# A change to a kernel

A Trainium2 kernel in raw Bass. Each change is traced through the code before it is run; then its result is given, and at the end why.

## The inputs

From the reference program:

~~~python
D_MODEL = 1024
BATCH = 1
SEQ = 256
DEPTH = 1
CTX_LEN = 256
GRID_W = 64
A_HEADS = 4
A_DK = 128
A_DV = 128
A_KW = A_HEADS * A_DK
A_VW = A_HEADS * A_DV
A_CHUNK = 64
B_GROUPS = 4
B_GW = 128
B_W = B_GROUPS * B_GW
B_CHUNK = 2 * GRID_W
D_FF = -(-8 * D_MODEL // (3 * 256)) * 256
N_MOD = 6
EPS = 1e-6
CTX_STATE_COLS = 2 * A_KW + A_VW
SPLIT_IDX = (A_KW, 2 * A_KW, 2 * A_KW + A_VW, 3 * A_KW + A_VW, 3 * A_KW + 2 * A_VW,
             3 * A_KW + 2 * A_VW + B_W, 3 * A_KW + 2 * A_VW + 2 * B_W,
             3 * A_KW + 2 * A_VW + 2 * B_W + D_MODEL)
IN_COLS = 3 * A_KW + 2 * A_VW + 2 * B_W + 2 * D_MODEL
DEPTH_2 = 2
N_MIXERS = 2
N_SB_LAYERS = (DEPTH_2 + 1) // 2
N_MLA_LAYERS = DEPTH_2 // 2
Q_BLOCK = 128
SB_HEADS = 16
SB_HEAD_DIM = D_MODEL // SB_HEADS
MLA_HEADS = 16
MLA_Q_LORA = 256
MLA_KV_LORA = 128
MLA_NOPE_DIM = 64
MLA_ROPE_DIM = 32
MLA_V_DIM = 64
ROPE_THETA = 10000.0
D_FF_2 = 2816
FFN_RESIDUAL_WEIGHT = 0.5
N_NORMS_PER_LAYER = 6
def setup_inputs(seed=0):
    out = dict(first_inputs(seed))
    for name, value in second_inputs(seed + 1).items():
        if name != "x":
            out[name + "_2"] = value
    return out
def setup_inputs(seed=0):
    import zlib
    import numpy as np
    out = dict(_drawn_inputs(seed))
    spreads = {}
    factors = {'ctx': 4.762,
     'c_ctx': 6.229,
     'b_mod': 3.159,
     'g_norm_a': 2.827,
     'ln_v_g': 5.714,
     'ln_v_b': 36.357,
     'b_s': 3.184,
     'mla_q_norm_2': 3.235}
    for name, (base, spread) in spreads.items():
        noise = np.random.default_rng([zlib.crc32(name.encode()), seed]).standard_normal(out[name].shape)
        drawn = base * np.exp(spread * noise) if base else spread * noise
        out[name] = __import__('jax').numpy.asarray(drawn.astype(out[name].dtype))
    for name, factor in factors.items():
        out[name] = (out[name] * factor).astype(out[name].dtype)
    return out
~~~

## The kernel

This version passes the check below. Parts that the changes do not touch are left out, as marked.

~~~python
from contextlib import ExitStack
import concourse.bass as bass
from concourse import mybir
F32 = mybir.dt.float32
F32R = mybir.dt.float32r
I32 = mybir.dt.int32
ALU = mybir.AluOpType
ACT = mybir.ActivationFunctionType
AX = mybir.AxisListType.X
P = 128
T = 256
D = 1024
# ... lines 13 to 17 left out
LAG = 4
UP = 44
FFN = {0: 0, 1: 1, 3: 2, 4: 3, 6: 4}
NEG = -1e30
MW = 448
PARTS = {"fg": 1, "iin": 4, "vin": 4, "up": 4, "sbv": 4, "mla": 4, "mod": 1, "down": 1, "wo": 1, "sbo": 1, "mlao": 1}
C_ID, C_ONE, C_TRI, C_NEG, C_INV, C_SGN, C_SEL, C_END = 0, 128, 256, 384, 512, 513, 514, 516
S_CC, S_BMOD, S_GMIX, S_GFFN, S_GFIN, S_GNA, S_LBG, S_NG2, S_QN, S_KVN, S_END = (
    0, 16, 64, 72, 80, 88, 89, 105, 201, 203, 204)
# ... lines 27 to 35 stand in the diff
    plan += [("wpa", i, 1024) for i in range(4)] + [("wpb", i, 1024) for i in range(4)]
    plan += [("wo", i, 1024) for i in range(8)]
    for v in range(7):
        if v == 2:
            plan += [("sbv", i, 1024) for i in range(8)]
            plan += [("sbqk", i, 1024) for i in range(16)]
            plan += [("sbo", i, 1024) for i in range(8)]
        elif v == 5:
            plan += [("mla", i, 2 * MW) for i in range(4)]
# ... lines 45 to 58 left out
    def at(self, kind, *of):
        return (self.sems[kind], self.value[kind, *of]) if self.known else (None, 0)
# ... lines 61 to 64 left out
class Ring:
    def __init__(self, tiles):
        self.tiles, self.place = tiles, {}
        self.restart()
    def restart(self):
        self.i, self.free, self.held = 0, {}, set()
    def take(self, name, free):
        n = len(self.tiles)
        while self.i % n in self.held:
            self.i += 1
        z, self.i = self.i % n, self.i + 1
        before = self.free.get(z)
        self.place[name], self.free[z] = z, free
        return self.tiles[z], before
    def hold(self, name):
        self.held.add(self.place[name])
    def release(self, name):
        self.held.remove(self.place[name])
    def of(self, name):
        return self.tiles[self.place.get(name, 0)]
# ... lines 85 to 93 left out
    def wait_ge(self, sem, value):
        if sem is not None and self.met.get(sem.num, 0) < value:
            self.met[sem.num] = value
            self.eng.wait_ge(sem, value)
def build(nc, a, out):
# ... lines 99 to 101 left out
    with ctx:
# ... lines 103 to 114 left out
        SILC = fixed("SILC", 256, shape=[P, 8, 32])
# ... lines 116 to 130 left out
        def tmp(name, kb, cols, n, dt=F32, shape=None):
            return Ring([at_(f"{name}{i}", shape or [P, cols], tmp_at + int(kb * 1024) + i * cols * 4, dt)
                         for i in range(n)])
        RB = [at_(f"RB{i}", [P, T], tmp_at + 1024 * i) for i in range(2)]
        TA = tmp("TA", 7, T, 2)
        SS = at_("SS", [P, 12, P], tmp_at)
        SL = tmp("SL", 0, T, 2)
        GG = tmp("GG", 2, T, 2)
        Y = tmp("Y", 4, 512, 2)
        PB = (base[0] + 31) // 32 * 32
        KB = 1024
        def ph(name, kb, shape, dt=F32):
            return at_(name, shape, PB + int(kb * KB), dt)
        BANK = Ring([ctx.enter_context(nc.psum_tensor(f"PS{i}", [P, 512], F32)) for i in range(8)])
# ... lines 145 to 147 left out
        NEGM = CST[:, C_NEG:C_NEG + 128]
        EPSV = VEC[:, 60:61]
        PIV = VEC[:, 61:62]
        VAC = VEC[:, 0:16].rearrange("p (k c) -> p k c", c=2)
        SSQ = [VEC[:, 16 + 4 * i:18 + 4 * i] for i in range(2)]
        RS = [VEC[:, 18 + 4 * i:20 + 4 * i] for i in range(2)]
        EPS4 = VEC[:, 62:63]
        RAW2 = [at_(f"RAW2_{i}", [P, 2048], slot_at + 8192 * i) for i in range(SLOTS)]
        FIRST = tuple(range(KD))
# ... lines 157 to 162 stand in the diff
        WST = ph("WST", 78, [P, 4, P])
        HH = ph("HH", 0, [P, KD, T], F32R)
        HL = ph("HL", 8, [P, KD, T], F32R)
        HCH = ph("HCH", 16, [P, KD, T], F32R)
        HCL = ph("HCL", 24, [P, KD, T], F32R)
        FX = ph("FX", 32, [P, 8, T])
        FC = ph("FC", 40, [P, 8, T])
        XF = ph("XF", 48, [P, KD, T])
        CT = ph("CT", 56, [P, 2, 1024])
        JK = ph("JK", 32, [P, 2, 1024])
        VTX = ph("VTX", 48, [P, 2, 512])
        VTC = ph("VTC", 52, [P, 2, 512])
        Q = ph("Q", 56, [P, 4, T])
        VB = ph("VB", 60, [P, 2, 512])
        S0 = ph("S0", 64, [P, 8, P])
        O = ph("O", 68, [P, 2, 512])
        OF = ph("OF", 92, [P, 4, T])
        OSQ = ph("OSQ", 56, [P, 2, 512])
        GA = ph("GA", 16, [P, 8, T])
# ... lines 182 to 188 stand in the diff
        PF = ph("PF", 20, [P, 4, T])
        DD = ph("DD", 24, [P, 4, T])
        RM = ph("RM", 28, [P, T])
        SC = ph("SC", 29.5, [P, 4, P])
        E0 = ph("E0", 80, [P, 4, T])
        E1 = ph("E1", 84, [P, 4, T])
        QI = ph("QI", 88, [P, 4, T])
        KI = ph("KI", 92, [P, 4, T])
        KT = ph("KT", 52, [P, 4, T])
# ... lines 198 to 210 left out
        XN = Ring([ph(f"XN{i}", 64 + 4 * i, [P, 1024]) for i in range(2)])
        TN = Ring([ph(f"TN{i}", 72 + 2 * i, [P, 512]) for i in range(2)])
# ... lines 213 to 220 left out
        QK = Ring([ph(f"QK{i}", 40 + 2 * i, [P, 2, T]) for i in range(2)])
        AB = Ring([ph(f"AB{i}", 60 + 1.5 * i, [P, 384]) for i in range(4)])
        LNB = Ring([ph(f"LNB{i}", 66 + 1.5 * i, [P, 384]) for i in range(4)])
        SPB = Ring([ph(f"SPB{i}", 72 + 1.5 * i, [P, 384]) for i in range(4)])
        AW = Ring([ph(f"AW{i}", 78 + 1.5 * i, [P, 384]) for i in range(4)])
        NU = ph("NU", 57, [P, 2, P], F32R)
        SPH = Ring([ph(f"SPH{i}", 44 + 1.5 * i, [P, 384], F32R) for i in range(4)])
        SPL = Ring([ph(f"SPL{i}", 50 + 1.5 * i, [P, 384], F32R) for i in range(4)])
# ... lines 229 to 242 left out
        PX = Ring([ph(f"PX{i}", 8 + 2 * i, [P, 512]) for i in range(4)])
        MOH = ph("MOH", 64, [P, 8, T], F32R)
        CH = ph("CH", 80, [P, 3, T], F32R)
        CL = ph("CL", 83, [P, 3, T], F32R)
        KR = ph("KR", 86, [P, T])
        MOL = ph("MOL", 80, [P, 8, T], F32R)
        PT = Ring([ph(f"PT{i}", 88 + 2 * i, [P, 512]) for i in range(3)])
        MX = Ring([ph(f"MX{i}", 94 + i / 32, [P, 4]) for i in range(6)])
        RD = Ring([ph(f"RD{i}", 94.25 + i / 32, [P, 4]) for i in range(4)])
# ... lines 252 to 258 stand in the diff
        LB = lambda i: LBV[:, 32 + i:33 + i]
        OMLB = lambda i: LBV[:, 40 + i:41 + i]
        L = lambda i: LBV[:, 8 * i:8 * i + 8]
        def two(t):
            return t.rearrange("p (a b) -> p a b", a=2)
        def four(t):
            return t.rearrange("p (a b) -> p a b", a=4)
        def c16(t):
            return t[:, :, :].rearrange("p h (n c) -> p (h n) c", c=64)
        def heads_of(va, h, n):
            return va[:, h, n * 520:(n + 1) * 520].rearrange("p (a b) -> p a b", b=65)[:, :, 0:64]
        def bc(v, n=64):
            return v.unsqueeze(2).to_broadcast([P, v.shape[1], n])
# ... lines 272 to 275 left out
        sig, at = V.sig, V.at
# ... lines 277 to 279 left out
        s_mod = {i: sem(f"s_mod{i}") for i in FIRST}
        s_const, s_ctx, s_xf, s_out = sem("s_const"), sem("s_ctx"), sem("s_xf"), sem("s_out")
        s_row, s_pos, s_x, s_ct = sem("s_row"), sem("s_pos"), sem("s_xrow"), sem("s_ctrow")
# ... lines 283 to 297 left out
        def bank(name, free):
            tile, before = BANK.take(name, free)
# ... lines 300 to 306 left out
        def pe_program(pe, e):
# ... lines 308 to 311 left out
            def pair(kind, i, name, free, xh, xl, ready):
                b, empty = bank(name, free)
# ... lines 314 to 324 left out
            def gate_step(src, k, *tiles):
                xh, xl, low = ((HH, HL, "hl"), (HCH, HCL, "hcl"))[src]
# ... lines 327 to 347 left out
            def values_part(kind, p, done, blocks):
                w, wl, split = weights(kind, p)
                pe.wait_ge(*split)
                for name, free, xh, xl, t in blocks:
                    if p == 0:
                        o_, empty = bank(name, free)
# ... lines 354 to 364 left out
            def turned_rows(out_, cols, c0, n):
                for z in range(n):
                    m = e.matmul(out_[:, z * P:(z + 1) * P], cols[:, c0 + z:c0 + z + 1].to_broadcast([P, P]), IDN,
# ... lines 368 to 374 left out
            rows = []
            def mr_kept(i):
                return at("act", "mr", i) if i in FIRST else at("mr", i)
            def mods_finish():
                while rows:
                    i = rows.pop(0)
                    b, empty = bank(("modt", i), ("mod", i))
                    pe.wait_ge(*mr_kept(i))
                    pe.wait_ge(*empty)
                    mr = MR.of(("mr", i))
                    if i // 4 in (2, 5):
                        m = e.matmul(b[:, 0:T], CST[:, C_SEL:C_SEL + 1].to_broadcast([P, P]), mr[:, :],
# ... lines 387 to 392 left out
            def mod_chunk(i, w, come):
# ... lines 394 to 396 left out
                for k in range(KD):
                    p0 = k % 4 * 32
                    m = e.matmul(b[p0:p0 + 32, 0:T], SILC[:, k, :], w[:, k * T:(k + 1) * T], start=(k < 4),
# ... lines 400 to 402 left out
                rows.append(i)
            def mod_first(i):
                mod_chunk(i, MC[i], (s_mod[i], 16))
            def mods(*chunks):
                for i in chunks:
                    j = chunk["mod", i]
                    mod_chunk(i, RAW2[slot[j]], (s_raw[slot[j]], 16 * (j // SLOTS + 1)))
                    used[j] = ("modp", i)
            def summed_rows(i, ring, n):
                b, empty = bank(("modt", i), ("mod", i))
                ma = ring.of(("ma", i))
                pe.wait_ge(*at("ma", i))
                pe.wait_ge(*empty)
                e.matmul(b[:, 0:n], ONE, ma[:, :, :] if n > T else ma[:, :], start=True,
                         stop=True).then_inc(*sig("modt", i))
            pe.wait_ge(*CONST)
            pe.wait_ge(*at("act", "silc"))
# ... lines 420 to 440 left out
            pe.wait_ge(*at("hcl", 7))
# ... lines 442 to 486 left out
            def gla_out(dr):
# ... lines 488 to 499 left out
                            e.matmul(b2[t][p0:p0 + 64, hs], SC[p0:p0 + 64, h, t * 64:t * 64 + 64],
                                     VTX[p0:p0 + 64, t, hs], start=True, stop=False, skip_group_check=True)
                        for p0 in (0, 64):
                            n = 2 * t + p0 // 64
                            z = n if dr == 0 else 3 - n
                            st = S0[:, 4 * dr + h, :] if z == 0 else SS[:, 3 * h + z - 1, :]
                            m = e.matmul(b2[t][p0:p0 + 64, hs], QI[:, h, n * 64:n * 64 + 64], st, start=False,
                                         stop=True, skip_group_check=True)
# ... lines 508 to 513 stand in the diff
                pe.wait_ge(*empty)
                for y in range(4):
                    m = e.transpose(b[:, y * P:(y + 1) * P], Pc[:, 2 * z + y // 2, (y % 2) * P:(y % 2 + 1) * P], IDN)
                m.then_inc(*sig("kc", z))
            vb_part(2)
            vb_part(3)
            for dr in range(2):
                b, empty = bank(("s0", dr), ("s0c", dr))
                pe.wait_ge(*at("kcc", 3))
                pe.wait_ge(*at("vc", 1, 1))
                pe.wait_ge(*empty)
                for h in range(4):
                    for t in range(2):
# ... lines 527 to 555 stand in the diff
                pe.wait_ge(*at("dve", "on o"))
                pe.wait_ge(*empty)
                for y in range(4):
# ... lines 559 to 565 stand in the diff
                b, empty = bank(("sg", g), ("sgd", g))
                pe.wait_ge(*at("dve", "lnv", 1, 2))
                pe.wait_ge(s_row, 64)
                pe.wait_ge(*empty)
                for n in range(2):
                    m = e.matmul(b[:, n * P:(n + 1) * P], GV[:, n, g * P:(g + 1) * P], WST[:, g, :],
                                 start=True, stop=True)
                m.then_inc(*sig("sg", g))
            plain("GB", 1, 19)
# ... lines 575 to 594 left out
            def turn(b, h, z):
                o_, empty = bank(("xt", b, h, z), ("tn", b, h, z) if b else ("tn1", h) if z else ("tn", 0, h, 1))
                src = XN.of(("x", h)) if b == 0 else X[:, h, :]
# ... lines 598 to 602 left out
            def wide(name, kind, i, h, free, lh, ll, first, last):
                w, wl, split = weights(kind, i)
                pe.wait_ge(*split)
                if first:
                    for n in range(2):
                        o_, empty = bank((*name, h, n), free(n))
# ... lines 609 to 615 left out
            def narrow(name, kind, i, h, free, first, last, n=512):
                w, wl, split = weights(kind, i)
                pe.wait_ge(*split)
                if first:
                    o_, empty = bank(name, free)
# ... lines 621 to 646 left out
            def out_step(name, kind, xh, xl, low, free):
                def step(p, h):
                    pe.wait_ge(*low(p, h))
                    m = wide((name,), kind, p, h, lambda n: free(h, n), xh[:, p, h * P:(h + 1) * P],
# ... lines 651 to 655 left out
            def ffn(v):
                def step(p, h):
# ... lines 658 to 673 left out
                    if v == 0 and h and 18 <= p < UP and p % 8 == 2:
                        summed_rows(LATE[(p - 18) // 8], TA, T)
# ... lines 676 to 695 left out
            def sb_back(h):
# ... lines 697 to 700 left out
                b, aw = BANK.of(("sbo", h // 2)), AW.of(("aw", h))
# ... lines 702 to 707 left out
            def sb_mid(h):
# ... lines 709 to 711 left out
                for z, ring in enumerate((SPH, SPL)):
                    sp = ring.of(("sp", h))
                    e.matmul(b[:, 0:384], NU[:, 0, :], sp[:, 0:384], start=False, stop=False, skip_group_check=True)
                    m = e.matmul(b[:, 128:256], NU[:, 1, :], sp[:, 256:384], start=False, stop=(z == 1),
                                 skip_group_check=True)
                m.then_inc(*sig("sbm", h))
            def sb_scores(h):
                p0, qk = 64 * (h % 2), QK.of(("qk", h // 2))
# ... lines 720 to 807 left out
            def scores(h, i):
# ... lines 809 to 822 left out
                e.matmul(masked, IDNR[:, :], NEGR[:, :].unsqueeze(1).to_broadcast([P, 2 if h else 4, P]), start=False,
                         stop=True, skip_group_check=True).then_inc(*sig("ms", h, i))
            def weights_turned(h, i):
                o_, empty = bank(("mt", h, i), ("pt", h, i))
                px = PX.of(("px", h, i))
# ... lines 828 to 832 left out
            def mixed(h, i):
# ... lines 834 to 837 left out
                o_, pt = BANK.of(("mo", h, g)), PT.of(("pt", h, i))
# ... lines 839 to 927 left out
        def act_program(ac, e):
            cursor = [0]
            def split(last):
                while cursor[0] <= min(last, len(plan) - 1):
                    j = cursor[0]
                    if plan[j][0] == "mod":
# ... lines 934 to 939 left out
            def split_to(kind, i):
                split(chunk[kind, i if kind == "mod" else 2 * i + 1] + 5)
            def rows_in(n):
                e.dma_start(GROW[n % 2][:, :], a["grow"][n:n + 1, :].to_broadcast([P, D])).then_inc(s_grow[n % 2], 16)
# ... lines 944 to 960 left out
            def mod_rows(i):
                mr, before = MR.take(("mr", i), ("modt", i))
# ... lines 963 to 969 left out
            e.activation(SILC[:, :, 0:2], c2, ACT.Silu).then_inc(*sig("act", "silc"))
# ... lines 971 to 992 left out
            for src, dst in enumerate((FX, FC)):
                for c in range(4):
                    ac.wait_ge(*at("fg", src, c))
                    e.activation(dst[:, 2 * c:2 * c + 2, :], two(BANK.of(("fg", src, c))[:, :]),
                                 ACT.Sigmoid).then_inc(*sig("fs", src, c))
                split(14 + src)
            split(chunk["iin", 3] + 5)
            for src, dst in enumerate((VTX, VTC)):
# ... lines 1001 to 1012 stand in the diff
                for r in ready:
                    ac.wait_ge(*r)
                e.activation(dst[:, 2 * c:2 * c + 2, :], two(BANK.of(("pl", nm, c))[:, :]),
                             ACT.Copy).then_inc(*sig("plc", nm, c))
                split_to("win", i)
            plain(Q, "Q", 0, 6)
            ac.wait_ge(*at("dve", "pcr", 3))
            e.activation(Pc[:, 0:4, :], Pc[:, 0:4, :], ACT.Exp).then_inc(*sig("pce", 0))
# ... lines 1021 to 1061 left out
                    ac.wait_ge(*at("kt", dr, z))
                    if dr:
                        ac.wait_ge(*at("gst", 0))
                    e.activation(KT[:, 2 * z:2 * z + 2, :], two(BANK.of(("kt", dr, z))[:, :]),
                                 ACT.Copy).then_inc(*sig("ktc", dr, z))
            split(chunk["vin", 1] + 5)
            for z in range(4):
                ac.wait_ge(*at("kc", z))
                e.activation(Kc[:, 2 * z:2 * z + 2, :], two(BANK.of(("kc", z))[:, :]),
# ... lines 1071 to 1095 stand in the diff
            e.activation(GV[:, :, :], VB[:, :, :], ACT.Gelu_apprx_tanh).then_inc(*sig("act", "gv"))
            ac.wait_ge(*at("plc", "UU", 1))
            e.activation(GU[:, :, :], UU[:, :, :], ACT.Gelu_apprx_tanh).then_inc(*sig("act", "gu"))
            ac.wait_ge(*at("o", 1, 1))
            e.activation(OSQ[:, :, :], O[:, :, :], ACT.Square).then_inc(*sig("act", "o sq"))
            ac.wait_ge(*at("dve", "bn"))
            e.activation(ST[:, 16:18], ST[:, 13:17:2], ACT.Sqrt, bias=EPSV, scale=1.0).then_inc(*sig("act", "ln rs"))
            ac.wait_ge(*at("dve", "on"))
            e.activation(ST[:, 24:32], ST[:, 40:48], ACT.Sqrt, bias=EPSV, scale=1.0 / P).then_inc(*sig("act", "on rs"))
# ... lines 1105 to 1115 stand in the diff
            plain(GB, "GB", 0, 18)
            plain(GB, "GB", 1, 19)
            ac.wait_ge(*at("sgm", 3))
            e.activation(AH[:, 4:8, :], GU[:, :, :], ACT.Copy).then_inc(*sig("act", "bh"))
            plain(GB, "GB", 2, 20)
            ac.wait_ge(*at("plc", "GA", 3))
            e.activation(GA[:, :, :], GA[:, :, :], ACT.Sigmoid).then_inc(*sig("act", "ga"))
            plain(GB, "GB", 3, 21)
            ac.wait_ge(*at("plc", "GB", 3))
            e.activation(GB[:, :, :], GB[:, :, :], ACT.Sigmoid).then_inc(*sig("act", "gb"))
            split_to("wpa", 0)
# ... lines 1127 to 1150 left out
            def scaled(h):
                tn, o_ = TN.of(("tn", 0, h, 1)), BANK.of(("xt", 0, h, 1))
# ... lines 1153 to 1161 left out
            def turned(b, h, z):
                for q, n in ((2, 4),) if z else ((0, 2), (1, 2)):
# ... lines 1164 to 1167 left out
                    e.activation(XH[:, 2 * q:2 * q + n, h * P:(h + 1) * P],
                                 four(TN.of(("tn", b, h, z))[:, :])[:, 2 * q - 4 * z:2 * q - 4 * z + n, :],
# ... lines 1170 to 1228 left out
            def gate(v, j, h):
                sl, before = SL.take(("sl", v, j, h), ("gg", v, j, h))
# ... lines 1231 to 1298 left out
            for pr in range(10):
                if 1 <= pr <= 8:
                    hs = (2 * pr - 2, 2 * pr - 1)
                    for h in hs:
                        ab, before = AB.take(("ab", h), ("ln", h))
# ... lines 1304 to 1306 left out
                    for h in hs:
                        ab = AB.of(("ab", h))
                        ac.wait_ge(*at("ab", h, 0))
                        e.activation(ab[:, :], ab[:, :], ACT.Exp, scale=-1.0).then_inc(*sig("ab", h, 1))
                    for h in hs:
                        ln, before = LNB.take(("ln", h), ("sp_", h))
                        ac.wait_ge(*at("ab", h, 1))
                        ac.wait_ge(*after(before))
                        e.activation(ln[:, :], AB.of(("ab", h))[:, :], ACT.Ln, bias=ONE[:, 0:1]).then_inc(*sig("ln", h))
                ahead = chunk["sbqk", 0] + min(2 * pr + max(5, min(pr + 2, 9)), 26)
                split(ahead - 2)
                if 1 <= pr <= 8:
                    for h in hs:
                        hi, before = SPH.take(("sp", h), ("sbm", h))
                        ac.wait_ge(*at("spm", h, 1))
                        ac.wait_ge(*after(before))
                        e.activation(hi[:, :], SPB.of(("sp_", h))[:, :], ACT.Copy).then_inc(*sig("sph", h))
# ... lines 1324 to 1326 left out
                if 1 <= pr <= 8:
                    for h in hs:
                        aw, before = AW.take(("aw", h), ("sbo", h))
# ... lines 1330 to 1334 left out
            e.dma_start(POS[:, :], a["pos"].to_broadcast([P, T])).then_inc(s_pos, 16)
# ... lines 1336 to 1347 left out
            def latents_turned(h):
# ... lines 1349 to 1351 left out
                e.activation(CH[:, :, hs], TN.of(("cg", h))[:, 0:384].rearrange("p (a b) -> p a b", a=3),
# ... lines 1353 to 1360 left out
            def rope_kept(g):
                ac.wait_ge(*at("kr", 1))
                for y in range(2):
                    r = ROPE[y]
                    m = e.activation(KF[r, 4 * g + y:4 * g + 4:2, :], KR[r, :].unsqueeze(1).to_broadcast([64, 2, T]),
# ... lines 1366 to 1372 left out
            def weighed(h, i):
                px, before = PX.take(("px", h, i), ("mt", h, i))
                b, mx = BANK.of(("ms", h, i)), MX.of(("mx", h, i))
# ... lines 1376 to 1382 left out
            def weights_turned(h, i):
                pt, before = PT.take(("pt", h, i), ("mo", h, i))
# ... lines 1385 to 1448 left out
        def dve_program(dv, e):
            cursor = [0]
            def split(last):
                while cursor[0] <= min(last, len(plan) - 1):
                    j = cursor[0]
                    if plan[j][0] == "mod":
# ... lines 1455 to 1461 left out
            def split_to(kind, i):
                split(chunk[kind, i if kind == "mod" else 2 * i + 1] + 5)
# ... lines 1464 to 1466 left out
            rows = []
            def mod_added(i):
                dv.wait_ge(*at("modt", i))
                b = BANK.of(("modt", i))
                if i // 4 in (2, 5):
                    n, c = i // 4 // 3, slice(i % 4 * T, i % 4 * T + T)
                    dv.wait_ge(s_grow[n], 16)
                    e.tensor_tensor(GROW[n][:, c], b[:, 0:T], GROW[n][:, c], ALU.add).then_inc(*sig("mod", i))
                else:
                    c0, step = (i, KD) if i in FIRST else (2 * i, 1)
                    e.tensor_tensor(MOD[:, c0:c0 + step + 1:step, :], two(b[:, 0:4]),
                                    SM[:, S_BMOD + c0:S_BMOD + c0 + step + 1:step].unsqueeze(2).to_broadcast([P, 2, 2]),
                                    ALU.add).then_inc(*sig("mod", i))
            def mods_finish():
                while rows:
                    mod_added(rows.pop(0))
            def mod_rows(i):
                mods_finish()
                mr, before = MR.take(("mr", i), ("modt", i))
# ... lines 1486 to 1488 left out
                rows.append(i)
            def mods(*chunks):
                for i in chunks:
                    mod_rows(i)
                    split_to("mod", i)
            def sums(i, ring, src, s, *came):
                ma, before = ring.take(("ma", i), ("modt", i))
                wide_, out_ = src.shape[1] == 2, ma
                dv.wait_ge(*after(before))
                for c in came:
                    dv.wait_ge(*c)
                for k in range(KD):
                    c = slice(k * T, (k + 1) * T)
                    w, o_ = (src[:, :, c], out_[:, :, :]) if wide_ else (src[:, c], out_[:, :])
                    if k == 0:
                        e.tensor_scalar(o_, w, s(k), None, ALU.mult).then_inc(*sig("dve", "ma", i, k))
                        continue
                    dv.wait_ge(*at("dve", "ma", i, k - 1))
                    m = e.scalar_tensor_tensor(o_, w, s(k), o_, ALU.mult, ALU.add)
                    m.then_inc(*(sig("dve", "ma", i, k) if k < KD - 1 else sig("ma", i)))
            def summed(i, n):
                g, c0 = i // 4 // 3, i % 4 * T
                dv.wait_ge(*at("modt", i))
                dv.wait_ge(s_grow[g], 16)
                e.tensor_tensor(GROW[g][:, c0:c0 + n], BANK.of(("modt", i))[:, 0:n], GROW[g][:, c0:c0 + n],
                                ALU.add).then_inc(*sig("mod", i))
# ... lines 1515 to 1520 left out
            def scaled_x(k):
                mod_added(k)
                dv.wait_ge(*at("mod", k))
                g = SM[:, S_GMIX + k:S_GMIX + k + 1].to_broadcast([P, 2])
# ... lines 1525 to 1540 left out
            def context_low(k):
                dv.wait_ge(*at("hch", k))
                e.scalar_tensor_tensor(HCL[:, k, :], XC[:, k, :], MOD[:, k, 1:2], HCH[:, k, :].bitcast(F32), ALU.add,
                                       ALU.subtract).then_inc(*sig("hcl", k))
# ... lines 1545 to 1547 left out
            e.memset(SILC[:, :, :], 0.0).then_inc(*sig("dve", "eps"))
# ... lines 1549 to 1580 left out
                    context_low(k - 1)
            dv.wait_ge(*at("dve", "lb", 5))
            split(9)
            for src, dst in enumerate((FX, FC)):
                for c in range(4):
                    dv.wait_ge(*at("fs", src, c))
                    for t in range(2):
                        i = 2 * c + t
                        e.tensor_scalar(dst[:, i, :], dst[:, i, :], OMLB(i), LB(i), ALU.mult,
# ... lines 1590 to 1595 stand in the diff
                e.tensor_tensor_scan(Pc[:, i, :], ONE[:, 0:1].to_broadcast([P, T]), Lc[:, i, :], 0.0, ALU.mult,
                                     ALU.add).then_inc(*sig("dve", "pcs", i))
            split_to("win", 6)
            for i in range(4):
                dv.wait_ge(*at("dve", "pcs", i))
                e.tensor_scalar(Pc[:, i, :], Pc[:, i, :], -1.0, Pc[:, i, T - 1:T], ALU.mult,
                                ALU.add).then_inc(*sig("dve", "pcr", i))
            dv.wait_ge(*at("dve", "pcs", 7))
            e.tensor_tensor(Pc[:, 4:8, :], Pc[:, 4:8, :], Lc[:, 4:8, :], ALU.subtract).then_inc(*sig("dve", "pcr", 4))
# ... lines 1605 to 1608 left out
            def plain(i):
                mods_finish()
                split_to("win", i)
# ... lines 1612 to 1671 left out
                                               ALU.mult, ALU.add).then_inc(*sig("ss", dr, z, h))
            def gla_out(dr):
                dv.wait_ge(*at("go", dr))
                for t in range(2):
                    b = BANK.of(("go", dr, t))
                    if dr == 0:
                        e.tensor_copy(O[:, t, :], b[:, :]).then_inc(*sig("o", 0, t))
                    else:
                        dv.wait_ge(*at("o", 0, t))
# ... lines 1681 to 1713 stand in the diff
            for t in range(2):
                e.bn_stats(ST[:, 6 * t:6 * t + 6], GV[:, t, :]).then_inc(*sig("dve", "bn", t))
                dv.wait_ge(*at("dve", "bn", t))
                m = e.bn_aggr(ST[:, 12 + 2 * t:14 + 2 * t], ST[:, 6 * t:6 * t + 6])
            m.then_inc(*sig("dve", "bn"))
            dv.wait_ge(*at("act", "o sq"))
            e.tensor_reduce(ST[:, 40:48], eight(OSQ), AX, ALU.add).then_inc(*sig("dve", "on"))
            dv.wait_ge(*at("act", "ln rs"))
            e.reciprocal(ST[:, 18:20], ST[:, 16:18]).then_inc(*sig("dve", "ln r"))
            dv.wait_ge(*at("dve", "ln r"))
            dv.wait_ge(s_row, 64)
            for t in range(2):
                e.tensor_scalar(GV[:, t, :], GV[:, t, :], ST[:, 12 + 2 * t:13 + 2 * t], ST[:, 18 + t:19 + t],
                                ALU.subtract, ALU.mult).then_inc(*sig("dve", "lnv", t, 0))
                dv.wait_ge(*at("dve", "lnv", t, 0))
                e.tensor_tensor(GV[:, t, :], GV[:, t, :], ROW[:, 0, :], ALU.mult).then_inc(*sig("dve", "lnv", t, 1))
                dv.wait_ge(*at("dve", "lnv", t, 1))
                e.tensor_tensor(GV[:, t, :], GV[:, t, :], ROW[:, 1, :], ALU.add).then_inc(*sig("dve", "lnv", t, 2))
            dv.wait_ge(*at("act", "on rs"))
            e.reciprocal(ST[:, 32:40], ST[:, 24:32]).then_inc(*sig("dve", "on r"))
            dv.wait_ge(*at("dve", "on r"))
            e.tensor_tensor(eight(O), eight(O), bc(ST[:, 32:40], P), ALU.mult).then_inc(*sig("dve", "on o"))
            dv.wait_ge(*at("act", "sg"))
# ... lines 1737 to 1751 stand in the diff
                            ALU.subtract).then_inc(*sig("dve", "al"))
            plain(18)
            for g in range(4):
                ta, before = TA.take(("sgd", g), ("sgm", g))
                dv.wait_ge(*at("sg", g))
                dv.wait_ge(*after(before))
                e.tensor_tensor(two(ta[:, :]), two(BANK.of(("sg", g))[:, 0:T]),
                                ROW[:, 2, g * P:(g + 1) * P].unsqueeze(1).to_broadcast([P, 2, P]),
                                ALU.add).then_inc(*sig("sgd", g))
# ... lines 1761 to 1792 left out
            split_to("wpa", 0)
# ... lines 1794 to 1797 left out
            merged(0, 0)
            merged(0, 1)
            split(chunk["wo", 3])
            merged(1, 0)
            split(chunk["wo", 4])
            merged(1, 1)
            scale_of("vf", 40, S_GFFN, 32, 0, 8)
            def updates(b, h):
                (banks, end), (grow, come) = block_end(b, h), rows_of(b)
# ... lines 1807 to 1813 stand in the diff
                    if b >= 2 and n == 0:
                        dv.wait_ge(*at("sq", b, h, 0))
                    e.tensor_tensor(y[:, :], BANK.of(banks[n])[:, :], grow[:, n * 512:(n + 1) * 512],
                                    ALU.mult).then_inc(*sig("y", b, h, n))
            def added(b, h):
                if b < 2:
                    dv.wait_ge(s_x, 16)
                    for n in (1, 0):
                        x = X[:, h, n * 512:(n + 1) * 512]
                        dv.wait_ge(*at("y", b, h, n))
                        e.tensor_tensor(x, x, Y.of(("y", b, h, n))[:, :], ALU.add).then_inc(*sig("xa", b, h, n))
# ... lines 1825 to 1832 left out
            def renewed(b, h, n):
# ... lines 1834 to 1836 left out
                if b == 0:
                    if n == 0:
                        XN.take(("x", h), None)
                    m = e.tensor_scalar(XN.of(("x", h))[:, c], x, r, None, ALU.mult)
# ... lines 1841 to 1843 left out
                else:
                    dv.wait_ge(*at("y", b, h, n))
                    m = e.scalar_tensor_tensor(x, Y.of(("y", b, h, n))[:, :], r, x, ALU.mult, ALU.add)
                m.then_inc(*sig("x", b, h, n))
            def first_scaled(h):
                tn, before = TN.take(("tn", 0, h, 0), ("xl", 0, h, 1))
                TN.take(("tn", 0, h, 1), ("xl", 0, h, 2))
# ... lines 1851 to 1859 left out
            def scaled(b, h, z):
                tn, before = TN.take(("tn", b, h, z), ("xl", b, h, 2 if z else 1))
# ... lines 1862 to 1866 left out
            def low_halves(b, h, q):
# ... lines 1868 to 1870 left out
                e.tensor_tensor(XL[:, s[0], s[1]], four(TN.of(("tn", b, h, q // 2))[:, :])[:, o % 4:o % 4 + n, :],
# ... lines 1872 to 1965 left out
            def gate(v, j, h):
                gg, before = GG.take(("gg", v, j, h), ("bt", v, j, h))
                dv.wait_ge(*at("sl", v, j, h))
                dv.wait_ge(*after(before))
                u, sl = BANK.of(("up", v, j, h))[:, T:2 * T], SL.of(("sl", v, j, h))
# ... lines 1971 to 1975 left out
            def blocks_turned(v, j, h):
# ... lines 1977 to 1980 left out
                e.transpose(BT[z][:, :, h, :], GG.of(("gg", v, j, h))[:, :].rearrange("p (q f) -> p q f", f=32)
# ... lines 1982 to 1989 left out
            def ffn(v):
                c0 = chunk["up", UP * FFN[v]]
                for p in range(UP + FT):
# ... lines 1993 to 2004 left out
                    if v == 0 and 18 <= p < UP and p % 8 == 2:
                        n = (p - 18) // 8
                        sums(LATE[n], TA, MLT, lambda k: VEC[:, k:k + 1], (s_mod[0], 16 * (n + 2)), at("dve", "silc"))
                    if v == 0 and 24 <= p < UP + 8 and p % 8 == 0:
                        summed(LATE[(p - 24) // 8], T)
# ... lines 2010 to 2052 left out
            for pr in range(10):
                if 1 <= pr <= 8:
                    for h in (2 * pr - 2, 2 * pr - 1):
                        sp, before = SPB.take(("sp_", h), ("spl", h))
                        dv.wait_ge(*at("ln", h))
                        dv.wait_ge(*after(before))
                        e.scalar_tensor_tensor(sp[:, :], BANK.of(("sbs", h))[:, 0:384], 0.0, LNB.of(("ln", h))[:, :],
                                               ALU.max, ALU.add).then_inc(*sig("sp_", h))
                    for h in (2 * pr - 2, 2 * pr - 1):
                        lo, before = SPL.take(("sp", h), ("sbm", h))
                        dv.wait_ge(*at("sph", h))
                        dv.wait_ge(*after(before))
                        e.tensor_tensor(lo[:, :], SPB.of(("sp_", h))[:, :], SPH.of(("sp", h))[:, :].bitcast(F32),
                                        ALU.subtract).then_inc(*sig("spl", h))
                if pr < 8:
                    qk, before = QK.take(("qk", pr), ("sbs", 2 * pr + 1))
# ... lines 2069 to 2082 left out
            def latents(h):
# ... lines 2084 to 2095 left out
                e.tensor_tensor(four(CN[:, h, 384:512]), KRT[:, h, 0:32].unsqueeze(1).to_broadcast([P, 4, 32]),
                                KRT[:, h, 32:64].unsqueeze(1).to_broadcast([P, 4, 32]),
                                ALU.add).then_inc(*sig("cn", h, 3))
            def latents_gained(h):
                cg, before = TN.take(("cg", h), ("cl", h))
# ... lines 2101 to 2105 left out
            def latents_low(h):
                hs = slice(h * P, (h + 1) * P)
                dv.wait_ge(*at("ch", h))
                e.tensor_tensor(CL[:, :, hs], TN.of(("cg", h))[:, 0:384].rearrange("p (a b) -> p a b", a=3),
# ... lines 2110 to 2119 left out
            def greatest(h, i):
                mx, before = MX.take(("mx", h, i), ("ex", h, i, 1 if h else 3))
# ... lines 2122 to 2125 left out
            def mixed(h, g):
                rd, before = RD.take(("rd", h, g), ("ot", h, g))
# ... lines 2128 to 2191 left out
        def pool_program(po, e):
# ... lines 2193 to 2201 left out
            for pr in range(1, 9):
                for h in (2 * pr - 2, 2 * pr - 1):
                    po.wait_ge(*at("sp_", h))
                    for z, o in enumerate((0, 256)):
                        causal(SPB.of(("sp_", h))[:, o:o + P], 1, [[1, P]], ALU.is_gt).then_inc(*sig("spm", h, z))
                for h in (2 * pr - 2, 2 * pr - 1):
                    po.wait_ge(*at("aw", h))
                    for z, o in enumerate((0, 256)):
                        causal(AW.of(("aw", h))[:, o:o + P], 1, [[1, P]], ALU.is_gt).then_inc(*sig("awm", h, z))
        def sp_program(sp, e):
            e.dma_start(SM[:, :], a["small"]).then_inc(s_const, 16)
            e.dma_start(CST[:, :], a["cst"]).then_inc(s_const, 16)
            def modulation(*chunks):
                for i in chunks:
                    e.dma_start(MC[i][:, :], a["mod"][i]).then_inc(s_mod[i], 16)
            def weights(j):
                kind, i, cols = plan[j]
                if j >= SLOTS:
                    sp.wait_ge(*at(*used[j - SLOTS]))
                elif j >= 2:
                    sp.wait_ge(*at("modp", FIRST[j - 2]))
                n = PARTS.get(kind, 2)
                src = a[kind][i // n - (4 if kind == "win" else 0)][:, i % n * cols:(i % n + 1) * cols]
                dst = RAW2[slot[j]] if kind == "mod" else RAW[slot[j]]
# ... lines 2226 to 2236 left out
            def gated_laid(v, j):
                n, z, _ = gated_of(v, j)
                sp.wait_ge(*at("bt", v, j, 1))
                e.dma_start(a["laid"][n].rearrange("t p x -> p t x"),
                            BT[z][:, :, :, :].rearrange("p (t c) h i -> p t (c h i)", t=2)).then_inc(s_laid[z], 16)
            def gated_back(v, j):
                n, z, come = gated_of(v, j)
                sp.wait_ge(s_laid[z], come)
                if n >= 2:
# ... lines 2246 to 2257 stand in the diff
                    p = i % UP if kind == "up" else UP + i % FT
                    v = tuple(FFN)[f]
                    if v == 0 and 18 <= p < UP + 6 and p % 8 == 2:
                        late((p - 18) // 8)
                    if 15 <= p <= UP + 11 and p % 4 == 3:
                        gated_laid(v, (p - 15) // 4)
                    if 17 <= p <= UP + 13 and p % 4 == 1:
                        gated_back(v, (p - 17) // 4)
            for h in range(2):
                sp.wait_ge(*at("x", 7, h, 1))
                e.dma_start(out[:, h, :], X[:, h, :]).then_inc(s_out, 16)
            sp.wait_ge(s_out, 32)
# ... lines 2270 to 2274 left out
        for ring in RINGS:
# ... lines 2276 to 2278 left out
def kernel(**inputs):
# ... lines 2280 to 2292 left out
    def rows(w):
# ... lines 2294 to 2333 left out
    arr = {
# ... lines 2335 to 2340 left out
        "rows": np.concatenate([g["ln_v_g"], g["ln_v_b"], g["b_s"].reshape(1, 512)], axis=0),
        "wst": g["w_s"][0].transpose(2, 0, 1),
        "pos": g["positions_2"],
        "mod": cols(wmod, 256),
        "fg": rows(win[:, 0:1024]),
# ... lines 2346 to 2350 left out
        "wo": rows(g["w_o"][0]),
        "up": np.concatenate([gated(w) for w in up], axis=0),
        "down": np.concatenate([rows(w.reshape(FT, 4, 32, D).transpose(0, 2, 1, 3).reshape(FT * P, D)) for w in down],
# ... lines 2354 to 2357 left out
        "sbo": rows(g["sb_w_out_2"][0]),
# ... lines 2359 to 2361 left out
        "mlao": rows(g["mla_w_out_2"][0]),
# ... lines 2363 to 2375 left out
~~~

## The check

Each version is built for the chip and then run in the instruction-level simulator with its race detector on. The run must end, and the outputs must be finite and agree with the reference within bounds. A version can fail by a data race, a semaphore race, a deadlock, NaN or inf, wrong values, a read of memory that it has not written, or a refusal by the build. The simulator fills memory that was never written with NaN and refuses most reads of bytes that still belong to an earlier tile.

## Change 1, to the kernel above

~~~diff
--- before.py
+++ after.py
@@ -27,9 +27,9 @@
 def weight_plan():
     plan = [("fg", k, 1024) for k in range(KD)] + [("iin", i, 1024) for i in range(4)]
     plan += [("win", i, 1024) for i in range(12, 16)] + [("vin", i, 1024) for i in range(4)]
-    nxt = 8
+    nxt = 12
     for i in range(10, 22):
-        n = 2 if i < 14 else 1 if i < 18 else 0
+        n = 2 if i < 14 else 0
         plan += [("mod", nxt + z, 2048) for z in range(n)]
         nxt += n
         plan += [("win", 2 * i + z, 1024) for z in range(2)]
@@ -157,6 +157,9 @@
         MC = {i: at_(f"MC{i}", [P, 2048], slot_at + 8192 * z) for z, i in enumerate(FIRST)}
         XC = ph("XC", 80, [P, KD, T])
         MR = Ring([at_(f"MR{i}", [P, T], tmp_at + 9216 + 1024 * i) for i in range(2)])
+        EARLY = (8, 10)
+        ME = {8: ph("ME0", 64, [P, 2, 2048]), 10: ph("ME1", 80, [P, 2, 2048])}
+        MA = Ring([ph(f"MA{i}", 60 + 2 * i, [P, 2, T]) for i in range(2)])
         LATE = (20, 21, 22, 23)
         MLT = ph("MLT", 88, [P, 2048])
         ROW = ph("ROW", 72, [P, 3, 512])
@@ -182,7 +185,7 @@
         GB = ph("GB", 24, [P, 8, T])
         OG = ph("OG", 40, [P, 4, T])
         UU = ph("UU", 44, [P, 4, T])
-        Lc = ph("Lc", 80, [P, 8, T])
+        Lc = ph("Lc", 64, [P, 8, T])
         Pc = ph("Pc", 88, [P, 8, T])
         Kc = ph("Kc", 80, [P, 8, T])
         LG = ph("LG", 16, [P, 4, T])
@@ -252,7 +255,7 @@
         NRM = ph("NRM", 94.5, [P, 2, 8])
         KRT = ph("KRT", 94.75, [P, 2, 64])
         KD_ = at_("KD_", [P, 4, T], x_at + 12288)
-        RINGS = (SPH, SPL, TA, MR, BANK, QK, AB, LNB, SPB, AW, PX, PT, MX, RD, SL, GG, Y, XN, TN)
+        RINGS = (SPH, SPL, TA, MR, MA, BANK, QK, AB, LNB, SPB, AW, PX, PT, MX, RD, SL, GG, Y, XN, TN)
         MSC = 1.0 / 96 ** 0.5
         ROPE = (slice(64, 128), slice(0, 64))
         NOPE = (slice(0, 64), slice(64, 128))
@@ -508,6 +511,8 @@
                 m.then_inc(*sig("go", dr))
             vb_part(0)
             vb_part(1)
+            for i in EARLY:
+                summed_rows(i, MA, 2 * T)
             for z in range(4):
                 b, empty = bank(("kc", z), ("kcc", z))
                 pe.wait_ge(*at("cx", z // 2))
@@ -527,29 +532,26 @@
                         m = e.matmul(b[:, h * P:(h + 1) * P], Kc[:, 4 * dr + h, t * P:(t + 1) * P],
                                      VTC[:, t, h * P:(h + 1) * P], start=(t == 0), stop=(t == 1))
                 m.then_inc(*sig("s0", dr))
-            mods(8)
+            mods(12)
             plain("OG", 0, 10)
-            mods(9)
+            mods(13)
             gla_scores(0)
-            mods(10)
+            mods(14)
             gla_states(0)
-            mods(11)
+            mods(15)
             plain("OG", 1, 11)
             gla_out(0)
-            mods(12)
+            mods(16)
             plain("UU", 0, 12)
-            mods(13)
+            mods(17)
             gla_scores(1)
-            mods(14)
+            mods(18)
             gla_states(1)
-            mods(15)
+            mods(19)
             plain("UU", 1, 13)
-            mods(16)
             gla_out(1)
             plain("GA", 0, 14)
-            mods(17)
             plain("GA", 1, 15)
-            mods(18)
             plain("GA", 2, 16)
             for z in range(2):
                 b, empty = bank(("ob", z), ("om", z))
@@ -559,7 +561,6 @@
                     h = 2 * z + y // 2
                     m = e.transpose(b[:, y * P:(y + 1) * P], O[:, y % 2, h * P:(h + 1) * P], IDN)
                 m.then_inc(*sig("ob", z))
-            mods(19)
             plain("GA", 3, 17)
             plain("GB", 0, 18)
             for g in range(4):
@@ -1001,12 +1002,10 @@
                 for t in range(2):
                     ac.wait_ge(*at("vt", src, t))
                     e.activation(dst[:, t, :], BANK.of(("vt", src, t))[:, :], ACT.Copy).then_inc(*sig("vc", src, t))
-            for i in range(3):
-                e.dma_start(ROW[:, i, :], a["rows"][i:i + 1, :].to_broadcast([P, 512])).then_inc(s_row, 16)
-            e.dma_start(WST[:, :, :], a["wst"]).then_inc(s_row, 16)
             e.preload_act_table_set("natural_log_exp_and_others")
             ac.wait_ge(*at("fm", 1, 7))
             ac.wait_ge(*at("hcl", 7))
+            ac.wait_ge(*at("ma", 8))
             e.activation(Lc[:, :, :], FC[:, :, :], ACT.Ln).then_inc(*sig("act", "ln c"))
             def plain(dst, nm, c, i, *ready):
                 ac.wait_ge(*at("pl", nm, c))
@@ -1071,25 +1070,27 @@
                              ACT.Copy, scale=-1.0).then_inc(*sig("kcc", z))
             gla_logs(0)
             vb_kept()
+            for i in range(3):
+                e.dma_start(ROW[:, i, :], a["rows"][i:i + 1, :].to_broadcast([P, 512])).then_inc(s_row, 16)
+            e.dma_start(WST[:, :, :], a["wst"]).then_inc(s_row, 16)
             gla_exps(0)
-            split_to("mod", 8)
+            split_to("mod", 12)
             gla_decays(0)
-            split_to("mod", 9)
+            split_to("mod", 13)
             plain(OG, "OG", 0, 10, at("cx", 1))
             gla_scores(0)
-            split_to("mod", 11)
+            split_to("mod", 15)
             gla_logs(1)
             plain(OG, "OG", 1, 11)
             gla_exps(1)
-            split_to("mod", 12)
+            split_to("mod", 16)
             gla_decays(1)
-            split_to("mod", 13)
+            split_to("mod", 17)
             plain(UU, "UU", 0, 12)
             gla_scores(1)
             rows_in(1)
-            split_to("mod", 15)
+            split_to("mod", 19)
             plain(UU, "UU", 1, 13)
-            split_to("mod", 16)
             e.preload_act_table_set("gelu_and_others")
             ac.wait_ge(*at("go", 1))
             ac.wait_ge(*at("vbc", 1))
@@ -1105,11 +1106,8 @@
             ac.wait_ge(*at("plc", "OG", 1))
             e.activation(SG[:, :, :], OG[:, :, :], ACT.Sigmoid).then_inc(*sig("act", "sg"))
             plain(GA, "GA", 0, 14, at("ge", 1, 3), at("o", 1, 1))
-            split_to("mod", 17)
             plain(GA, "GA", 1, 15)
-            split_to("mod", 18)
             plain(GA, "GA", 2, 16)
-            split_to("mod", 19)
             plain(GA, "GA", 3, 17)
             ac.wait_ge(*at("om", 1))
             e.activation(AH[:, 0:4, :], OF[:, :, :], ACT.Copy).then_inc(*sig("act", "ah"))
@@ -1590,6 +1588,9 @@
                                         ALU.add).then_inc(*sig("fm", src, i))
                 split(14 + src)
             split(chunk["iin", 3] + 5)
+            for i in EARLY:
+                sums(i, MA, ME[i], lambda k: SILC[:, k, 0:1], (s_mod[i // 2], 48), at("act", "silc"))
+                dv.wait_ge(*at("ma", i))
             e.tensor_copy(VEC[:, 0:KD], SILC[:, :, 0]).then_inc(*sig("dve", "silc"))
             dv.wait_ge(*at("act", "ln c"))
             for i in range(8):
@@ -1681,33 +1682,34 @@
                         e.tensor_tensor(O[:, t, :], O[:, t, :], b[:, :], ALU.add).then_inc(*sig("o", 1, t))
             split(chunk["vin", 1] + 5)
             gla_sums(0)
+            for i in EARLY:
+                summed(i, 2 * T)
             for dr in range(2):
                 dv.wait_ge(*at("s0", dr))
                 e.tensor_copy(S0[:, 4 * dr:4 * dr + 4, :], four(BANK.of(("s0", dr))[:, :])).then_inc(*sig("s0c", dr))
             split(chunk["vin", 3] + 5)
             gla_inputs(0)
-            mods(8)
+            mods(12)
             gla_decays(0)
             plain(10)
-            mods(9)
+            mods(13)
             gla_scores(0)
-            mods(10)
+            mods(14)
             gla_states(0)
-            mods(11)
+            mods(15)
             gla_sums(1)
             plain(11)
             gla_out(0)
             gla_inputs(1)
-            mods(12)
+            mods(16)
             gla_decays(1)
             plain(12)
-            mods(13)
+            mods(17)
             gla_scores(1)
-            mods(14)
+            mods(18)
             gla_states(1)
-            mods(15)
+            mods(19)
             plain(13)
-            mods(16)
             gla_out(1)
             eight = lambda v: v[:, :, :].rearrange("p a (b c) -> p (a b) c", c=P)
             dv.wait_ge(*at("act", "gv"))
@@ -1737,15 +1739,12 @@
             e.tensor_tensor(SG[:, :, :], SG[:, :, :], OG[:, :, :], ALU.mult).then_inc(*sig("dve", "silu og"))
             dv.wait_ge(*at("dve", "silu og"))
             plain(14)
-            mods(17)
             plain(15)
-            mods(18)
             plain(16)
             for z in range(2):
                 dv.wait_ge(*at("ob", z))
                 e.scalar_tensor_tensor(OF[:, 2 * z:2 * z + 2, :], two(BANK.of(("ob", z))[:, :]), SM[:, S_GNA:S_GNA + 1],
                                        SG[:, 2 * z:2 * z + 2, :], ALU.mult, ALU.mult).then_inc(*sig("om", z))
-            mods(19)
             plain(17)
             dv.wait_ge(*at("act", "ah"))
             e.tensor_tensor(AL[:, 0:4, :], OF[:, :, :], AH[:, 0:4, :].bitcast(F32),
@@ -1807,7 +1806,7 @@
                 dv.wait_ge(*end)
                 dv.wait_ge(*come)
                 if b < 2:
-                    dv.wait_ge(*at("mod", 23 if b else 11))
+                    dv.wait_ge(*at("mod", 23 if b else 10))
                 for n in (1, 0):
                     y, before = Y.take(("y", b, h, n), ("xa" if b < 2 else "x", b, h, n))
                     dv.wait_ge(*after(before))
@@ -2246,12 +2245,21 @@
                     sp.wait_ge(*at("gl", *gated_before(n - 2)))
                 e.dma_start(RG[z][:, :, :, :].rearrange("p q h i -> p q (h i)"),
                             a["laid"][n].rearrange("t (a j) (c x) -> (j c) (t a) x", a=4, c=4)).then_inc(s_back[z], 16)
+            def early(i, *free):
+                for f in free:
+                    sp.wait_ge(*f)
+                for z in range(2):
+                    e.dma_start(ME[i][:, z, :], a["mod"][i + z]).then_inc(s_mod[i // 2], 16)
             def late(n):
                 if n:
                     sp.wait_ge(*at("ma", LATE[n - 1]))
                 e.dma_start(MLT[:, :], a["mod"][LATE[n]]).then_inc(s_mod[0], 16)
             for j in range(KD, len(plan)):
                 weights(j)
+                if j == 9:
+                    early(8)
+                if j == 14:
+                    early(10, at("hcl", 7))
                 kind, i, _ = plan[j]
                 if kind in ("up", "down"):
                     f = i // (UP if kind == "up" else FT)
~~~

### Trace

1. Hunks in order.
 - Plan: mod chunks 12..19 stay in the weight stream, two before each of win groups 10..13; 8..11 leave it.
 - New tiles: ME[8] at 64 KB and ME[10] at 80 KB, 16 KB each; MA ring at 60 and 62 KB, 2 KB each. Lc moves from 80 to 64 KB. MA joins RINGS.
 - PE: two `summed_rows(i, MA, 2 * T)` after `vb_part(1)`; mods renumbered 12..19, later ones removed.
 - ACT: ROW and WST loads move after `vb_kept()`; `ln c` waits on `ma 8`; splits renumbered.
 - DVE: two `sums` before the VEC copy, two `summed` after `gla_sums(0)`, mods renumbered, and `updates` waits on `mod 10`.
 - SP: `early(8)` after j=9; `early(10, hcl 7)` after j=14.

2. Are all modulation chunks still produced? The plan gives i=10: 12,13; 11: 14,15; 12: 16,17; 13: 18,19. FIRST covers 0..7, ME[8] covers 8,9, ME[10] covers 10,11, and LATE covers 20..23. Stream positions: vin is 16..19, mod12/13 are 20,21, win20/21 are 22,23, and so on to mod18/19 at 32,33 and win26/27 at 34,35. PE, ACT and DVE name only 12..19 in their printed mods and splits. No printed line asks for `chunk["mod", 8..11]`. Complete.

3. Arithmetic of the new path. `sums` sees `src.shape[1] == 2`, so `w = src[:, :, c]` is [P,2,256], the scalar is `SILC[:, k, 0:1]` ([P,1] fp32) and the output is MA [P,2,256]. Eight k trips sum silu(c) times the weight rows. The ONE matmul sums partitions into every row of b[:, 0:512], 2048 bytes, exactly one bank. `summed` gives g = 8//4//3 = 0 with c0 = 0 for chunk 8 and c0 = 512 for chunk 10; both write 512 columns, filling GROW[0] 0..1023. LATE already takes its scalars from VEC, a copy of the same SILC column. Each DVE step waits for the previous one through `at("dve", "ma", i, k - 1)`; the Trainium skill's Vector engine page says that the DRAIN after every DVE op does not make a same-engine read-after-write safe. One PSUM input per DVE add is legal.

4. Can a reused s_mod count satisfy the wrong wait? s_mod[4] is 16 after MC[4]. PE waits for 16 in `mod_first(4)`. `early(8)` adds 2 x 16, and DVE waits for 48. The danger is early increments mixing with MC[4]'s while PE still waits; the skill's DMA page warns that engine completions of two flying DMAs can fill one count. SP reaches `early(8)` after `weights(9)`. The branch `sp.wait_ge(*at("modp", FIRST[j - 2]))` at j=9 names chunk 7, after PE took all eight, if SLOTS is 10. FIRST has eight entries, so that branch serves at most j=2..9, which fits ten slots; the constant itself is left out. The wait for 48 equals the full total. For s_mod[5] the same holds at j=14, later still. Ordered.

5. Who owns 64..80 KB? `early(8)` writes it near the start. The printed early tiles include XF 48..56, CT 56..64 and XC 80..88; none overlaps. Lc (64..72) is written by ACT after `ac.wait_ge(*at("ma", 8))`, signalled by the k=7 step, the last read of ME[8]. ROW 72..78 and WST 78..80 are now loaded from the ACT queue, later than that same wait. S0 and O (64..72) are DVE writes that follow the Lc reads (scan, `pcr 4`) on the same queue. ROW readers still wait on `s_row, 64`: 3 x 16 + 16. The old ROW position would have clashed with ME[8]; the move covers it.

6. Who owns 80..96? XC is read up to `context_low(7)`; `early(10)` waits on `hcl 7`, and each hcl waits on its hch, the other printed XC reader. Pc (88..96) is written by the DVE scan after sums(10), with `dv.wait_ge(*at("ma", i))` between. Kc (80..88) is written by ACT after `kc`, which PE issues after waiting on `ma 10`. No race on the printed lines.

7. MA at 60..64 lies under CT and VB. CT's contents feed XC and thus hcl, which precedes sums on DVE. VB is written by `vb_kept`, after the accumulation whose last part is `vb_part(3)`; PE issues `summed_rows` before it. The skill's TensorE page says matmuls complete in program order, so MA has been read by then. The vb_kept wait itself is left out, but it likely takes the signal at the end of the accumulation over p = 0..3.

8. Deadlock? DVE reaches sums after `split(chunk["iin", 3] + 5)` = split(16), so SP must already have passed j=14 and issued `early(10)`. SP's wait on hcl 7 needs only DVE work ahead of the fg loop. ACT waits on `ma 8`, which needs no later ACT step.

9. Banks: modt 8 and 10 plus four kc banks; if two vb banks are held, all eight are taken. The next take, s0(0), then meets vb 0's bank and waits on `vbc 0`, which ACT gives in `vb_kept`; modp 12 is the take that meets modt 8's bank and waits on `mod 8`. DVE gives that in `summed`, after `gla_sums(0)` and before s0c. gla_sums(0) follows ACT's gla_logs(0), whose printed predecessors are kcc, fed by kc, issued before s0. The cycle does not form. GROW[0]'s load is not among the printed ACT lines between kcc and the old mod 8 add, so it is issued earlier and `s_grow[0] >= 16` can be met.

10. Renumbered mods. split_to("mod",19) = 33+5 = 38; weights(38) waits on used[28], mod 16, long consumed. mods(19) leaves row 19 pending, and DVE's plain(13) calls mods_finish first; PE's plain is left out but ran the same pairing before. `mod 10` follows `mod 8` on DVE, so the `updates` wait covers all of GROW[0].

11. MA in RINGS restarts between passes, and PE finds its places by the same names as DVE's takes.

12. No fault was met. The riskiest access is the ME[8] load reusing s_mod[4] over 64..80 KB; the modp wait at j=9 orders its count and `ma 8` protects its bytes. Some risk remains in left-out early tiles and plain helpers. The forecast is a pass.

Verdict before the run: it passes the check (chance of passing: 85 in 100).

### Result

The version passed the check. It also gave the right result on a Trainium2 chip.

## Why change 1 passed

A near version failed with a data race:

~~~text
RaceCondition: Single-core race (core 0)
WRITE(Pc_151) without proper synchronization with prior op READ(ME1_123) which is DVE instruction #110, but this WRITE is only synchronized with DVE instructions through #109.
[cut]
~~~

From that version to this one:

~~~diff
--- before.py
+++ after.py
@@ -1591,4 +1591,5 @@
             for i in EARLY:
                 sums(i, MA, ME[i], lambda k: SILC[:, k, 0:1], (s_mod[i // 2], 48), at("act", "silc"))
+                dv.wait_ge(*at("ma", i))
             e.tensor_copy(VEC[:, 0:KD], SILC[:, :, 0]).then_inc(*sig("dve", "silc"))
             dv.wait_ge(*at("act", "ln c"))
~~~

The easiest place to break is 88..96 KB. `ME[10]`, a [P, 2, 2048] tile at 80 KB, covers 80..96, and `Pc` starts at 88. On DVE the k=7 step of `sums` for chunk 10 is the last read of `ME[10]`, and DVE's `tensor_tensor_scan` then writes `Pc`. Inside `sums`, each step waits only for `k - 1`, so nothing there waits for the last step itself. `dv.wait_ge(*at("ma", i))` does, because k=7 signals `("ma", i)`.

The near version lacks just that line. Its message fits: the read of ME1 is #110, and the `Pc` write is ordered only through #109. Likely #109 is the k=6 step and #110 the k=7 step. `ln c` does not help, since ACT waits on `ma 8`, not on `ma 10`.

The rule comes from the message: being later on the DVE queue does not count as ordering; a met wait does. The skill's Vector engine page measures stale read-after-write without a semaphore. It also says that a next op that is not held starts before the pipe is empty, but that one intervening DVE op removed that staleness; `e.tensor_copy(VEC[:, 0:KD], ...)` stands between here. Harm from the near version on a chip is therefore doubtful, and not run.

The trace in hindsight. Step 6 decided it: it named `Pc` at 88..96 over `ME[10]` and the wait between them, the pair in the near message. Some side statements are false. Step 6 calls the `hch` step "the other printed XC reader", but the only printed read of `XC` is in `context_low`; another false statement is in step 8.

Step 5 closes S0 and O after the Lc reads with "on the same queue"; the near message shows that this alone is not ordering for the checker, so that closure is insufficient. Step 8's "needs only DVE work" is false: the `MOD` columns that `context_low` reads come from `mod_added`, which waits on PE's `modt`. It also leaves out `dv.wait_ge(*at("hch", k))`, whose signaller is not printed.

SLOTS as 10 (steps 4, 10), the `vb_kept` wait (7), the `gla_sums` order and GROW[0]'s load (9) and the ring restart (11) rest on left-out lines. The pass does not confirm each of these; it shows that no fault came of them in the simulator, and the reported chip run adds only a right result.

To carry over. When a new DMA-filled tile shares bytes with a later tile written by the same Vector queue that reads it, check for a wait that covers the last read, such as one on its own signal, or an explicit drain; a chain that waits on each previous step leaves the final one uncovered.
